# A change to a kernel

A Trainium2 kernel in Tile. Each change is traced through the code before it is run; then its result is given, and at the end why.

## The inputs

From the reference program:

~~~python
D_MODEL = 1024
BATCH = 1
SEQ = 256
DEPTH = 2
CTX_LEN = 256
GRID_W = 64
EPS = 1e-6
N_BRANCH = 4
BRANCH_W = 512
Q_BLOCK = 128
ROPE_BASE = 10000.0
MLA_HEADS = 8
MLA_NOPE = 64
MLA_ROPE = 32
MLA_V = 64
MLA_Q_RANK = 256
MLA_KV_RANK = 128
NA_HEADS = 8
NA_HEAD_DIM = 64
NA_WIN_R = 8
NA_WIN_C = 16
HY_WIDTH = 512
HY_ORDER = 2
HY_SHORT = 3
HY_EMB = 33
HY_FFN = 64
HY_TARGET = 1e-2
HY_FAST_DECAY_PCT = 0.3
HY_SLOW_DECAY_PCT = 1.5
GLA_HEADS = 4
GLA_DK = 64
GLA_DV = 128
GLA_GATE_RANK = 16
GLA_TAU = 16.0
GLA_CHUNK = 64
IN_TOTAL = (MLA_Q_RANK + MLA_KV_RANK + MLA_ROPE + MLA_HEADS * MLA_V
            + 4 * NA_HEADS * NA_HEAD_DIM + (HY_ORDER + 2) * HY_WIDTH
            + 2 * GLA_HEADS * GLA_DK + 2 * GLA_HEADS * GLA_DV + 2 * GLA_GATE_RANK
            + N_BRANCH * D_MODEL)
Z_NAMES = ('mla_z', 'na_z', 'hy_z', 'gla_z')
kernel_name = 'hybrid_parallel_mla_na_hyena_gla'
~~~

The reference program's inputs, by name, type and shape:

~~~text
x: float32 [1, 256, 1024]
c: float32 [1, 1024]
ctx: float32 [1, 256, 1024]
c_ctx: float32 [1024]
ada_w: float32 [2, 1024, 3072]
ada_b: float32 [2, 3072]
pre_g: float32 [2, 1024]
post_g: float32 [2, 1024]
w_in: float32 [2, 1024, 10688]
mla_q_norm: float32 [2, 256]
mla_w_uq: float32 [2, 256, 768]
mla_kv_norm: float32 [2, 128]
mla_w_ukv: float32 [2, 128, 1024]
na_rpb: float32 [2, 8, 15, 31]
hy_conv_w: float32 [2, 3, 1536]
hy_conv_b: float32 [2, 1536]
hy_pe_w1: float32 [2, 33, 64]
hy_pe_b1: float32 [2, 64]
hy_pe_freq: float32 [2, 2, 64]
hy_pe_w2: float32 [2, 64, 64]
hy_pe_b2: float32 [2, 64]
hy_pe_w3: float32 [2, 64, 2048]
hy_skip: float32 [2, 2, 512]
gla_wg2: float32 [2, 2, 16, 256]
gla_bg: float32 [2, 2, 256]
gla_norm: float32 [2, 128]
w_branch: float32 [2, 4, 512, 1024]
w_out: float32 [2, 1024, 1024]
~~~

## The kernel

This version passes the check below. Parts that the changes do not touch are left out, as marked.

~~~python
import math
from contextlib import ExitStack, nullcontext
import numpy as np
import concourse.bass as bass
import concourse.tile as tile
from concourse import mybir
F32 = mybir.dt.float32
F32R = mybir.dt.float32r
U8 = mybir.dt.uint8
AF = mybir.ActivationFunctionType
ALU = mybir.AluOpType
AX = mybir.AxisListType
P = 128
D = 1024
KT = D // P
# ... lines 16 to 19 left out
GRID_W = 64
EPS = 1e-6
CHUNK = 64
# ... lines 23 to 36 left out
    for name, at in (
        [(z, _start(z)) for z in Z_NAMES]
        + [(f"na_{c}", _start("na_qkv") + 512 * i) for i, c in enumerate("qkv")]
        + [(f"hy_{c}", _start("hy_proj") + 512 * i) for i, c in enumerate(("x1", "x2", "u"))]
        + [("gla_qk", _start("gla_qk")), ("gla_v", _start("gla_v"))]
        + [(f"merge{i}", _start("merge") + 512 * i) for i in range(8)]
# ... lines 43 to 53 left out
PAR = {}
# ... lines 55 to 60 left out
def _constants():
# ... lines 62 to 76 left out
    lo, hi = math.log(1e-2) / 1.5, math.log(1e-2) / 0.3
# ... lines 78 to 90 left out
    sc = 96.0 ** -0.5
# ... lines 92 to 99 left out
def _pieces(w, k, n):
    b, rows, cols = w.shape
    return w.reshape(b, rows // (k * P), k, P, cols // n, n).transpose(0, 4, 1, 3, 2, 5).reshape(b, -1)
def _layout(x, c, ctx, c_ctx, ada_w, ada_b, pre_g, post_g, w_in, mla_q_norm, mla_w_uq, mla_kv_norm, mla_w_ukv, na_rpb,
            hy_conv_w, hy_conv_b, hy_pe_w1, hy_pe_b1, hy_pe_freq, hy_pe_w2, hy_pe_b2, hy_pe_w3, hy_skip, gla_wg2, gla_bg,
            gla_norm, w_branch, w_out):
    L = DEPTH
# ... lines 107 to 129 left out
    put("q_norm", mla_q_norm.reshape(L, 2, P).transpose(0, 2, 1))
    put("kv_norm", mla_kv_norm.reshape(L, 1, P).transpose(0, 2, 1))
# ... lines 132 to 137 left out
    put("b2", np.concatenate([hy_pe_b2, hy_pe_b2], axis=1)[:, :, None])
    put("f2", np.concatenate([hy_pe_freq[:, 1]] * 2, axis=1)[:, :, None])
    d["par"] = par
    perm = np.concatenate([np.arange(8, 16), np.arange(0, 8), np.arange(24, 32), np.arange(16, 24)])
# ... lines 142 to 145 left out
    d["w_uq"] = mla_w_uq[:, :, np.concatenate(qcols)].reshape(L, 2, P, 1024).transpose(0, 2, 1, 3)
    kv = np.arange(1024).reshape(8, 128)
    d["w_ukv"] = mla_w_ukv[:, :, np.concatenate([kv[:, :64].ravel(), kv[:, 64:].ravel()])]
# ... lines 149 to 152 left out
    bias = np.full((L, 8, 4, GRID_W, 4, GRID_W), f32(-1e30))
    for r in range(4):
        for rr in range(4):
            bias[:, :, r, :, rr, :] = np.where(inside, na_rpb[:, :, rr - r + 7][:, :, dcol], f32(-1e30))
    d["na_bias"] = bias.reshape(L, 8, 2, P, 256).transpose(0, 1, 3, 2, 4)
    d["w1"] = hy_pe_w1
    d["w2"] = np.concatenate([hy_pe_w2, hy_pe_w2], axis=2)
    d["w3"] = np.concatenate([hy_pe_w3, hy_pe_w3], axis=1)
    d["skip"] = hy_skip
# ... lines 162 to 168 stand in the diff
PI_C2 = float(np.float32(TWO_PI - PI_C1))
PI_C3 = float(np.float32(TWO_PI - PI_C1 - PI_C2))
PI_MAX = 3.1415925
MAGIC = 12582912.0
ADA_AT = (6.0, 8.0, 6.0, 11.0, 15.0, 17.0, 17.5, 19.5)
WAIT = {
    "ada_sum": (1.34, 0.38),
# ... lines 176 to 179 left out
    "norm_ab": (0.16, 0.79),
    "norm_step": (1.25, 0.61),
    "filt_in": (3.1, 4.0),
    "filt_sin1": (6.0, 15.54),
    "filt_sin2": (6.0, 4.8),
    "filt_w3": (4.0, 3.22),
    "filt_step": (0.5, 0.59),
    "filt_sum": (10.0, 11.8),
    "filt_norm": (7.2, 15.6),
# ... lines 189 to 194 stand in the diff
    "latents": (10.5, 12.0),
    "latents_out": (4.21, 0.7),
    "mla_keys": (1.6, 1.78),
    "mla_v": (0.32, 0.22),
    "mla_k": (0.8, 0.5),
    "mla_q": (0.25, 0.5),
    "mla_q_out": (1.7, 1.69),
# ... lines 202 to 218 left out
    "gla_keys": (6.0, 6.0),
    "gla_kT": (0.9, 1.07),
    "gla_at": (0.5, 0.5),
    "gla_scores": (6.1, 4.0),
    "gla_o": (2.0, 0.57),
    "merged": (4.6, 3.55),
    "merged_step": (0.48, 0.0),
# ... lines 226 to 232 stand in the diff
class Block:
    def __init__(self, ctx, tc, dram, out):
        self.tc, self.nc, self.d, self.out = tc, tc.nc, dram, out
        pool = lambda name, bufs, **kw: ctx.enter_context(tc.tile_pool(name=name, bufs=bufs, **kw))
        self.const = pool("const", 1)
        self.small = pool("small", 1)
        self.hp = pool("hp", 1)
        self.mg = pool("mg", 4)
        self.raw = pool("raw", 3)
# ... lines 242 to 245 left out
        self.tp = pool("tp", 15)
# ... lines 247 to 249 left out
        self.pa = pool("pa", 4, space=bass.MemoryType.PSUM)
        self.pt = pool("pt", 2, space=bass.MemoryType.PSUM)
# ... lines 252 to 256 left out
    def spawn(self, gen, prio):
        t = Task(gen, prio, self.clock)
        i = len(self.tasks)
        while i and self.tasks[i - 1].prio > prio:
            i -= 1
        self.tasks.insert(i, t)
        return t
    def drive(self):
        while self.tasks:
            go, soon = None, None
            for t in self.tasks:
# ... lines 268 to 271 left out
                if t.ready <= self.clock:
                    go = t
                    break
                soon = t.ready if soon is None else min(soon, t.ready)
            if go is None:
                assert soon is not None, "tasks wait for one another"
# ... lines 278 to 288 left out
    def wait(self, name):
        return WAIT[name][self.l]
    def name(self, base):
        self.n += 1
        return f"{base}_{self.n}"
    def S(self, base="s", shape=(P, 512)):
        return self.s.tile(list(shape), F32, tag="s", name=self.name(base))
    def T(self, base="t", shape=(P, 512)):
        return self.tp.tile(list(shape), F32, tag="t", name=self.name(base))
# ... lines 298 to 302 left out
    def pair(self, pool, base):
        tag = "s" if pool is self.s else "t"
        return [pool.tile([P, 512], F32R, tag=tag, name=self.name(base)) for _ in range(2)]
    def G(self, base, shape=(P, 512)):
        return self.gt.tile(list(shape), F32, tag="gt", name=self.name(base))
    def t(self, cols, base="tiny"):
        return self.tiny.tile([P, cols], F32, tag=f"t{cols}", name=self.name(base))
    def ps(self, pool, base, shape=(P, 512)):
        return pool.tile(list(shape), F32, tag="ps", name=self.name(base))
    def mul(self, eng, out, a, b):
        eng.tensor_tensor(out=out, in0=a, in1=b, op=ALU.mult)
    def add(self, eng, out, a, b):
        eng.tensor_tensor(out=out, in0=a, in1=b, op=ALU.add)
    def sub(self, eng, out, a, b):
        eng.tensor_tensor(out=out, in0=a, in1=b, op=ALU.subtract)
    def stt(self, out, a, s, b, op0, op1):
        self.nc.vector.scalar_tensor_tensor(out=out, in0=a, scalar=s, in1=b, op0=op0, op1=op1)
    def ts(self, out, a, s1, op0, s2=None, op1=None, eng=None):
        kw = {} if op1 is None else {"op1": op1}
        (eng or self.nc.vector).tensor_scalar(out=out, in0=a, scalar1=s1, scalar2=s2, op0=op0, **kw)
    def mm(self, out, lhsT, rhs, start=True, stop=True, skip=False, cost=None):
        self.nc.tensor.matmul(out, lhsT, rhs, start=start, stop=stop, skip_group_check=skip)
        if cost is None:
            cols = 1
            for w in rhs.shape[1:]:
                cols *= w
            cost = cols / 2400 if rhs.dtype == F32R else 4 * max(cols, 64) / 2400
        self.clock += cost
    def mm3(self, out, l, r, start, stop):
        self.mm(out, l[0], r[0], start, False, skip=True)
        self.mm(out, l[0], r[1], False, False, skip=True)
        self.mm(out, l[1], r[0], False, stop, skip=True)
# ... lines 335 to 340 stand in the diff
        nc.gpsimd.tensor_scalar(out=m, in0=ss, scalar1=scale, scalar2=EPS, op0=ALU.mult, op1=ALU.add)
        nc.gpsimd.tensor_tensor(out=r, in0=m, in1=self.mhalf[:, :cols], op=ALU.pow)
        return r
    def split(self, hi, lo, src, lo_eng=None):
        self.nc.scalar.copy(hi, src)
        self.sub(lo_eng or self.nc.vector, lo, src, hi.bitcast(F32))
    def piece(self, src, k, n, spare=False):
        nc = self.nc
        raw = self.raw.tile([P, 1024], F32, tag="raw", name=self.name("raw"))
        nc.sync.dma_start(raw[:, : k * n], src.rearrange("(p f) -> p f", p=P))
        out = []
        m = k * n // 2
        for f in range(2):
            if spare:
                hi, lo = (t[:, :m] for t in self.pair(self.s, "w"))
            else:
                hi, lo = (self.wp.tile([P, 512], F32R, tag=tag, name=self.name(tag))[:, :m] for tag in ("wh", "wl"))
            sl = slice(f * m, (f + 1) * m)
            nc.scalar.copy(hi, raw[:, sl])
            self.sub(nc.vector, lo, raw[:, sl], hi.bitcast(F32))
            out += [[t[:, i * n : i * n + n] for t in (hi, lo)] for i in range(k // 2)]
# ... lines 362 to 365 left out
    def w_tok(self, l, name):
        return self.rows([self.w_in(l, name, i, 2, 512) for i in range(4)])
# ... lines 368 to 371 left out
    def rows(halves):
# ... lines 373 to 384 left out
        ps = self.ps(self.pmm, base)
# ... lines 386 to 391 left out
        ps = self.ps(self.pmm, "pc")
# ... lines 393 to 400 left out
    def setup(self):
        nc, d = self.nc, self.d
        C = self.const
        cc = C.tile([P, KT, 2], F32, tag="cc", name="cc")
        nc.scalar.dma_start(cc, d["cc"])
        self.par = []
        self.mhalf = C.tile([P, 4], F32, tag="mhalf", name="mhalf")
# ... lines 408 to 413 left out
        nc.scalar.activation(th, cc, AF.Tanh, scale=0.5)
# ... lines 415 to 419 left out
    def load_first(self):
        nc, d = self.nc, self.d
        C = self.const
# ... lines 423 to 429 left out
    def setup_rest(self):
        nc, d = self.nc, self.d
        C = self.const
        self.kr_tab = C.tile([P, 2, 2, 32], F32, tag="kr_tab", name="kr_tab")
        nc.sync.dma_start(self.kr_tab, d["kr_tab"])
        self.causal = C.tile([P, 2, P], U8, tag="causal", name="causal")
# ... lines 436 to 443 left out
    def pp(self, l, name, i=0, rows=P):
        o, _ = PAR[name]
        return self.par[l][:rows, o + i : o + i + 1]
    def ada_load(self, l, part, j, half, tiles):
        src = self.d["ada_w"][l, part, j, half].rearrange("p k n -> p (k n)")
# ... lines 449 to 452 left out
    def ada_raw(self):
        return [self.raw.tile([P, 1024], F32, tag="raw", name=self.name("adaw"))]
# ... lines 455 to 457 left out
    def ada_sum(self, l, part, j, rows):
        nc = self.nc
        o, _ = PAR["sel"]
        sel = self.par[l][:, o : o + 2]
        ps = self.ps(self.pt, "adat")
# ... lines 463 to 471 left out
        dst = self.ab[l][:, :, part, 2 * j : 2 * j + 2]
# ... lines 473 to 477 left out
        return self.small.tile([P, 256], F32, tag=f"rows{i}", name=self.name("rows"))
    def ada_first(self, pieces):
        for j in range(4):
            yield 0
            for part in range(2):
# ... lines 483 to 486 left out
                rows = self.ada_rows(part)
# ... lines 488 to 491 left out
    def ada_rest(self):
        for l, part in ((0, 2), (1, 0), (1, 1), (1, 2)):
            for j in range(4):
                rows = self.ada_rows(j % 2)
                for half in range(2):
                    w = self.ada_load(l, part, j, half, self.ada_raw())
                    yield self.wait("ada_load")
                    ps = self.ps(self.pa, "ada")
                    self.ada_mm(half, w, ps, True, True)
                    if half:
                        self.add(self.nc.vector, rows, rows, ps[:, 0:256])
                    else:
                        self.nc.vector.tensor_copy(rows, ps[:, 0:256])
                    yield self.wait("ada_gap")
                self.ada_sum(l, part, j, rows)
            if l == 1 and part == 1:
                self.abq[1] = 4
    def gates(self, l, streams):
        nc, d = self.nc, self.d
        out = {s: [] for s in streams}
        for half in range(2):
            sl = slice(half * 512, half * 512 + 512)
            pg = self.T("pg")
            nc.gpsimd.dma_start(pg, d["post_g"][l : l + 1, sl].to_broadcast([P, 512]))
            for s in streams:
                g = self.S("gate")
                nc.gpsimd.dma_start(g, self.gate[l][1 - s : 2 - s, sl].to_broadcast([P, 512]))
                self.mul(nc.gpsimd, g, g, pg)
                out[s].append(g)
        return out
    def norm_in(self, l, s, xt):
        nc = self.nc
        yield self.wait("norm_first" if l == 0 else "norm")
        v = 1 - s
        ab = self.ab[l]
        xn = []
        for i in range(2):
            ss = self.t(1, "ss")
            a = [self.T("xn"), self.T("xn")]
# ... lines 531 to 545 stand in the diff
            for kk in range(2):
# ... lines 547 to 552 stand in the diff
                if kk:
                    nc.scalar.activation(h32[:, kk, :], ps[:, kk, :], AF.Identity, scale=a, bias=b)
                else:
                    self.ts(h32[:, kk, :], ps[:, kk, :], a, ALU.mult, b, ALU.add)
            self.split(*self.hT(s, 2 * q, 0, 256, 2), h32, nc.vector if q % 2 else nc.gpsimd)
            self.hq[s] = q + 1
            yield self.wait("norm_step")
    def sin_of(self, ps, l, bn, fn):
# ... lines 561 to 563 left out
        self.ts(arg, ps, self.pp(l, bn), ALU.add, self.pp(l, fn), ALU.mult)
        self.ts(k, arg, 1.0 / TWO_PI, ALU.mult, MAGIC, ALU.add)
        self.ts(k, k, MAGIC, ALU.subtract)
        self.stt(r, k, -PI_C1, arg, ALU.mult, ALU.add)
        self.stt(arg, k, -PI_C2, r, ALU.mult, ALU.add)
        self.stt(r, k, -PI_C3, arg, ALU.mult, ALU.add)
        self.ts(r, r, PI_MAX, ALU.min, -PI_MAX, ALU.max)
# ... lines 571 to 580 left out
    def filter_in(self, l, n):
# ... lines 582 to 587 left out
        skip = (self.T if l else self.S)("skip")
# ... lines 589 to 596 left out
    def filters(self, l, loaded=None):
# ... lines 598 to 600 left out
        ps = self.ps(self.pa, "f1")
# ... lines 602 to 605 left out
        ps = self.ps(self.pa, "f2")
# ... lines 607 to 613 left out
        for n in range(2):
            f, ab = {}, {}
            win = win or self.window(self.T)
            skip, w3s = more[n] if more else self.filter_in(l, n)
            parts = []
            for dr in range(2):
                w3 = w3s[dr]
                hi, lo = self.F("w3h", F32R, "gh"), self.F("w3l", F32R, "gl")
# ... lines 622 to 645 left out
            sm = {}
# ... lines 647 to 651 left out
            for im in range(2):
                r = []
                for e in range(2):
                    ps = self.ps(self.pa, "hd")
                    self.mm(ps, self.dft[:, 2 * e + im, :], sm[e] if im == 0 else f[0, e])
                    t = self.F("hd")
                    self.mul(nc.vector, t, ps, rn)
                    r.append(t)
                    yield self.wait("filt_dft")
                if im == 0:
                    self.add(nc.gpsimd, r[0], r[0], skip)
                a = self.F("ha")
                self.add(nc.gpsimd, a, r[0], r[1])
                self.sub(nc.vector, r[0], r[0], r[1])
# ... lines 666 to 668 left out
    def zgate(self, l, name, outs, merge_tiles=False):
        nc = self.nc
        g = []
        lo = outs[0] * 256
        for ct in range(4):
            ps = yield from self.proj_chan(l, name, ct, outs)
            if merge_tiles:
                if ct % 2 == 0:
                    pair = self.M("zg")
                z = pair[:, ct % 2, :]
            else:
                z = self.S("zg")
            nc.scalar.activation(z[:, lo:], ps[:, lo:], AF.Tanh, scale=0.5)
            self.stt(z[:, lo:], z[:, lo:], 1.0, ps[:, lo:], ALU.add, ALU.mult)
            g.append(z)
# ... lines 684 to 728 stand in the diff
    def values(self, units, pts, v, ys, g, ct, s):
        yield lambda: all(u.done for u in units) and g() and self.filt_task.done
        py = self.ps(self.pa, "y")
        nb = 2 * len(pts[0])
        for b in range(nb):
            for h in range(2):
                self.mm(py[64 * h : 64 * h + 64, 0:256], v(b, ct * P + 64 * h, ct * P + 64 * h + 64), pts[h][b // 2][:, b % 2, :],
                        b == 0, b == nb - 1, cost=0.22)
        sl = slice(s * 256, s * 256 + 256)
        self.gated(ys, ct, py[:, 0:256], g()[ct][:, sl], sl)
        yield self.wait("values_out")
    def gated(self, ys, ct, src, g, sl):
        nc = self.nc
        y = self.T("y32")
        self.mul(nc.vector, y[:, sl], src, g)
        self.split(ys[0][ct][:, sl], ys[1][ct][:, sl], y[:, sl], nc.gpsimd)
    def latent_in(self, l, ws, streams, outs, lats):
        ps = {2 * s + i: self.ps(self.pa if s == 1 - l else self.pmm, "pa") for s in streams for i in range(2)}
        for tt, q in [(tt, q) for q in (0, 1) for tt in ps] + [(tt, q) for tt in ps for q in (2, 3)]:
# ... lines 748 to 751 left out
            for a, b in ((0, 448),) if l == 0 else ((0, 224), (224, 448)) if tt // 2 in outs else ((256, 448),):
                for kt in (2 * q, 2 * q + 1):
                    w = [t[:, a % n : a % n + b - a] for t in ws(a // n)(kt)]
                    self.mm3(ps[tt][:, a:b], self.hT(tt // 2, kt, tt % 2 * P, tt % 2 * P + P), w, kt == 0 and a != 224, kt == KT - 1)
            if q == 3:
                lats.append(self.spawn(self.latents(l, ps[tt], tt, tt // 2 in outs), 0))
    def latents(self, l, ps, tt, full):
        nc = self.nc
        s = tt // 2
        xt, kr, junk = self.T("xt"), self.T("kr"), self.T("junk")
        ss = self.t(2, "lss")
        if full:
            nc.scalar.activation(junk[:, 0:256], ps[:, 0:256], AF.Square, scale=1.0 / 16, accum_out=ss[:, 0:1])
# ... lines 765 to 772 stand in the diff
        if s == 1:
            v4 = lambda a: a.rearrange("p (h s e) -> p h s e", h=2, s=2)
            self.mul(nc.gpsimd, kr[:, 64:96], kr[:, 0:32], self.kr_tab[:, tt - 2, 0, :])
            self.mul(nc.gpsimd, v4(kr[:, 96:128]), v4(kr[:, 0:32])[:, :, ::-1, :], v4(self.kr_tab[:, tt - 2, 1, :]))
            self.add(nc.gpsimd, kr[:, 0:32], kr[:, 64:96], kr[:, 96:128])
# ... lines 778 to 794 stand in the diff
        lo = outs[0] * 256
        raw = self.ada_raw()[0]
        nc.sync.dma_start(raw, d["w_ukv"][l])
        wk = [self.pair(self.s, "wukv") for _ in range(2)]
        for i in (1, 0):
            self.split(*wk[i], raw[:, i * 512 : i * 512 + 512])
        tab = self.S("qtab", (P, 2, 256))
        nc.gpsimd.dma_start(tab, d["q_tab"])
        ks = [self.pair(self.s, "k") for _ in range(2)]
        for h, rows in ((0, slice(64, 128)), (1, slice(0, 64))):
            kh, kl = (t[rows, :] for t in ks[h])
            self.split(kh, kl, self.rotT[rows, :], nc.gpsimd)
        yield self.wait("mla_keys")
        v = []
        for tt in range(4):
            if tt % 2 == 0:
                pair = self.M("mlav")
            v.append(pair[:, tt % 2, :])
            ps = self.ps(self.pa, "mv")
            self.mm3(ps, [t[:, tt * P : tt * P + P] for t in self.ckvT], wk[1], True, True)
            nc.scalar.copy(v[tt], ps)
            yield self.wait("mla_v")
        def load_q(ct):
            raw = self.ada_raw()[0][:, 0:512]
            nc.sync.dma_start(raw.rearrange("p (b n) -> p b n", b=2), d["w_uq"][l, :, :, ct * 256 : ct * 256 + 256])
            return raw
        wq_next = load_q(0)
        for ct in range(4):
            wq = self.pair(self.tp, "wuq")
# ... lines 824 to 833 left out
            for h in range(2):
# ... lines 835 to 837 left out
                hi, lw = self.pair(self.tp, "q")
                q = self.T("q")
                if lo == 0:
                    sc = self.q_ctx[:, h : h + 1]
# ... lines 842 to 853 left out
        for tt in range(4):
# ... lines 855 to 858 left out
    def na_qk(self, l, outs, qs, ks):
        nc = self.nc
        lo = outs[0] * 256
        for ct in range(4):
            yield lambda: self.na_ct >= ct - 2
            for streams, dst, scale in ((outs, qs, 0.125), ((0, 1), ks, 1.0)):
                ps = yield from self.proj_chan(l, "na_q" if dst is qs else "na_k", ct, streams)
                a = streams[0] * 256
                hi, lw = self.pair(self.s, "qk")
# ... lines 868 to 870 left out
    def na(self, l, outs, qs, ks, v, g, ys):
        nc, d = self.nc, self.d
        for ct in range(4):
            self.na_ct = ct
            bias = []
# ... lines 876 to 883 left out
    def short_conv(self, l, which, ps, ct, outs, keep=False):
        nc = self.nc
        lo = outs[0] * 256
# ... lines 887 to 914 left out
    def hyena_gate(self, l, outs, g):
        lo = outs[0] * 256
# ... lines 917 to 923 left out
    def hyena(self, l, outs, u, x1, g2, ys):
        nc = self.nc
        for n in range(2):
            H = []
# ... lines 928 to 931 left out
            for s in outs:
                ua, ub = [], []
                for im in range(2):
                    po = self.ps(self.pa, "uo")
# ... lines 936 to 947 left out
                for k, uu in enumerate((ua, ub)):
                    e1, e2 = (nc.vector, nc.gpsimd) if k == 0 else (nc.vector, nc.vector)
                    hr, hi = H[2 * k], H[2 * k + 1]
# ... lines 951 to 973 left out
                else:
                    sl = slice(s * 256, s * 256 + 256)
                    for ct in range(4):
                        ps = self.ps(self.pt, "yc")
                        for e in range(2):
                            for im in range(2):
                                self.mm(ps[:, e * P : e * P + P], pq[e][im][:, ct * P : ct * P + P], self.dft[:, 4 + 2 * e + im, :],
# ... lines 981 to 983 left out
                        self.mul(nc.vector, tv(y[:, sl]), ps[:, 0:256].rearrange("p (e j) -> p e j", e=2), tv(g2[ct][:, sl]))
                        self.split(ys[0][ct][:, sl], ys[1][ct][:, sl], y[:, sl], nc.gpsimd)
# ... lines 986 to 988 left out
    def gla_in(self, l, outs):
        nc = self.nc
        lo = outs[0] * 256
        q, k = [], []
        for ct in range(4):
            ps = yield from self.proj_chan(l, "gla_qk", ct, outs if ct < 2 else (0, 1))
            t = self.S("gqk")
            if ct < 2:
                nc.scalar.activation(t[:, lo:], ps[:, lo:], AF.Copy, scale=0.125)
                q.append(t)
            else:
                nc.scalar.copy(t, ps)
                k.append(t)
        v = yield from self.tok_values(l, "gla_v")
        return q, k, v
    def gla(self, l, outs, qkv, g, ys):
# ... lines 1005 to 1018 stand in the diff
                self.ts(mx, ps, bg, ALU.add, 0.0, ALU.max)
                self.sub(nc.vector, mx, mn, mx)
                la[p, r], es[p, r] = mn, mx
                yield self.wait("gla_logit")
        last = None
        for f, bias in ((AF.Exp, 0.0), (AF.Ln, 1.0)):
            for e in es.values():
                with self.tc.issue_after(last) if last is not None else nullcontext():
                    i = nc.scalar.activation(e, e, f, bias=bias)
                last = i.ins if hasattr(i, "ins") else i
# ... lines 1029 to 1056 stand in the diff
            yield self.wait("gla_turn")
        yield self.wait("gla_out")
    def gla_dir(self, p, r, outs, la, q, k, v, o):
        nc = self.nc
        lo = outs[0] * 256
        flip = (lambda a: a) if r == 0 else (lambda a: a[:, ::-1])
        order = list(range(8)) if r == 0 else [3, 2, 1, 0, 7, 6, 5, 4]
        mid, last = (31, 63) if r == 0 else (32, 0)
        b = self.T("gb")
        nc.vector.tensor_tensor_scan(out=flip(b), data0=self.scan_mask, data1=flip(la), initial=0.0, op0=ALU.mult, op1=ALU.add)
        bv = b.rearrange("p (c t) -> p c t", t=CHUNK)
# ... lines 1068 to 1070 left out
        self.sub(nc.gpsimd, fe, bl, bm)
        if r == 0:
            self.add(nc.gpsimd, fe[:, 0:7], fe[:, 0:7], bm[:, 1:8])
        else:
            self.add(nc.gpsimd, fe[:, 1:8], fe[:, 1:8], bm[:, 0:7])
            self.add(nc.gpsimd, fe[:, 0:1], fe[:, 0:1], bm[:, 7:8])
        f = self.t(8, "ff")
        nc.scalar.activation(f, fe, AF.Exp, scale=1.0 / 16)
        self.sub(nc.vector, bv, bv, bm.unsqueeze(2).to_broadcast([P, 8, CHUNK]))
        eq, kt_ = b, self.T("ktl")
# ... lines 1081 to 1091 stand in the diff
            self.tr(ps[:, tt, :], kt_[:, tt * P : tt * P + P])
        kT = self.T("kT", (P, 4, P))
        nc.scalar.copy(kT, ps)
        yield self.wait("gla_kT")
        kv = [self.ps(self.pt, "kv0"), self.ps(self.pt, "kv1")]
        for par in range(2):
            for c in order[:-1]:
                if c % 2 != par:
                    continue
                rows = slice(64 * par, 64 * par + 64)
                for h in range(2):
                    self.mm(kv[par][64 * h : 64 * h + 64, (c // 2) * P : (c // 2) * P + P], kT[rows, c // 2, h * 64 : h * 64 + 64],
                            v(c // 2, (2 * p + h) * P, (2 * p + h) * P + P)[rows], cost=0.11)
        st = {}
        u = None
        sbufs = [self.T("st", (P, 4, P)) if n // 4 in [i // 4 for i, c in enumerate(order) if i and c // 4 in outs] else None for n in (0, 4)]
        ut = self.T("ut", (P, 4, P))
        for n, c in enumerate(order[:-1]):
            src = kv[c % 2][:, (c // 2) * P : (c // 2) * P + P]
            un = ut[:, n % 4, :]
            if u is None:
                nc.vector.tensor_copy(un, src)
            else:
                self.stt(un, u, f[:, order[n - 1] : order[n - 1] + 1], src, ALU.mult, ALU.add)
            u = un
            nxt = order[n + 1]
            if nxt // 4 in outs:
# ... lines 1119 to 1160 stand in the diff
        for s in outs:
            for t in range(2):
                ps = yield from self.tok(w, self.hT, KT, s, t, "pj")
                gates[s, t] = self.G("gt")
                self.nc.scalar.activation(gates[s, t], ps, AF.Tanh, scale=0.5)
        return gates
    def branch_w(self, l, i, c):
        return self.rows([self.piece(self.d["w_branch"][l, i, c, j], 2, 512) for j in range(2)])
    def merge_one(self, w, s, t, c, g, ys, merged, first, eng=None):
        lhs = lambda s, kt, a, b: [y[kt][:, s * 256 + a : s * 256 + b] for y in ys]
        ps = yield from self.tok(w, lhs, 4, s, t, "br")
        dst = merged[s, c][:, t, :]
        if first:
            self.stt(dst, g, 1.0, ps, ALU.add, ALU.mult)
        else:
            self.stt(g, g, 1.0, ps, ALU.add, ALU.mult)
            self.add(eng or self.nc.gpsimd, dst, dst, g)
    def turn_merged(self, s, half, merged, mT):
# ... lines 1179 to 1183 left out
        hi, lo = mT[s]
        for i in range(2):
            ps = self.ps(self.pt, "mt", (P, 4, P))
            for kk in range(4):
                self.tr(ps[:, kk, :], merged[s, half][:, i, kk * P : kk * P + P])
            hv, lv = hi[:, 4 * half : 4 * half + 4, i * P : i * P + P], lo[:, 4 * half : 4 * half + 4, i * P : i * P + P]
            nc.scalar.activation(hv, ps, AF.Copy, scale=0.25)
            self.stt(lv, ps, 0.25, hv.bitcast(F32), ALU.mult, ALU.subtract)
            yield self.wait("merged_step")
        yield self.wait("merged_out")
    def project_out(self, l, streams, mT, turns, gate):
        nc, d = self.nc, self.d
        ws = {half: self.rows([self.piece(d["w_out"][l, half, j], 2, 512, half == 1) for j in range(4)]) for half in (1, 0)}
        for s in streams:
            o = {}
            for i in range(2):
                tt = 2 * s + i
                ss = self.t(2, "pss")
                x = [self.T("x") for _ in range(2)]
                for half in range(2):
                    nc.gpsimd.dma_start(x[half], (d["xin"] if l == 0 else self.xres)[tt][:, half * 512 : half * 512 + 512])
                if i == 0:
                    ps = {half: self.ps(self.pmm, "wo") for half in (1, 0)}
                for step in (0, 1) if i == 0 else ((0, 1),):
                    for half in (1, 0):
                        if i:
                            ps[half] = self.ps(self.pmm, "wo")
                        for k in (step,) if i == 0 else step:
                            yield lambda: turns[s, k].done
                            for kt in range(4 * k, 4 * k + 4):
                                self.mm3(ps[half], [t[:, kt, i * P : i * P + P] for t in mT[s]], ws[half](kt), kt == 0, kt == KT - 1)
                                yield 0
                        if i == 0 and step == 0:
                            continue
                        if i == 0:
                            o[half] = self.M("o")
                        junk = self.T("junk")
# ... lines 1221 to 1228 stand in the diff
                    self.stt(y, y, r, x[half], ALU.mult, ALU.add)
                    if l == DEPTH - 1:
                        nc.sync.dma_start(self.out[i][:, sl], y)
                    elif s == 1:
                        nc.gpsimd.dma_start(self.xres[tt][:, sl], y)
            if l < DEPTH - 1:
                self.spawn(self.norm_in(l + 1, s, [o[0], o[1]]), 0)
    def layer(self, l, ws):
        nc, d = self.nc, self.d
        self.l = l
        outs = (0, 1) if l < DEPTH - 1 else (1,)
# ... lines 1240 to 1246 stand in the diff
            ws = lambda c: w
        else:
            halves = {c: self.rows(self.w_latent(l, (2 * c, 2 * c + 1))) for c in (1, 0)}
            ws = halves.get
        for g in ((0, 1),) if l == 0 else ((1,), (0,)):
            a = self.spawn(self.latent_in(l, ws, g, outs, lats), 0)
            if g[0] in outs:
                yield lambda: a.done
        gz = {}
        ys = self.ytiles()
        def start_mla():
            yield lambda: len(lats) == 4 and all(t.done for t in lats)
            yield from self.mla(l, outs, lambda: gz.get("mla"), ys)
        mla = self.spawn(start_mla(), 1)
        gz["mla"] = yield from self.zgate(l, "mla_z", outs, True)
        qkv = yield from self.gla_in(l, outs)
        if l == 0:
            self.rest = self.spawn(self.ada_rest(), 2)
        gates = yield from self.gate_list(l, 0, (0,), outs)
        yield lambda: mla.done
        for s in outs:
            for half in range(2):
                merged[s, half] = self.M("merged")
        box = {}
        yield from self.merge_list(l, 0, (0,), gates, ys, merged, True)
        gla = self.spawn(self.gla(l, outs, qkv, lambda: gz.get("gla"), box), 1)
# ... lines 1273 to 1298 left out
        self.units, self.pvs = [], []
# ... lines 1300 to 1327 left out
    def main(self):
        nc, d = self.nc, self.d
        self.setup()
        self.h, self.ht, self.hq, self.abq, self.aq = {}, {}, [0, 0], [0, 0], 0
# ... lines 1332 to 1339 left out
        xt = {}
# ... lines 1341 to 1380 left out
~~~

## The check

Each version is built for the chip and then run in the instruction-level simulator with its race detector on. The run must end, and the outputs must be finite and agree with the reference within bounds. A version can fail by a data race, a semaphore race, a deadlock, NaN or inf, wrong values, a read of memory that it has not written, or a refusal by the build. The simulator fills memory that was never written with NaN and refuses most reads of bytes that still belong to an earlier tile. Tile gives a tile its slot at its first write; tiles of one tag take their slots in the order in which the code first writes them, while other ready work may be reordered; a deadlock over slots is found when the kernel is built.

## Change 1, to the kernel above

~~~diff
--- before.py
+++ after.py
@@ -162,7 +162,7 @@
     wg = np.zeros((L, 32, 2, 2, P), f32)
     for r in range(2):
         wg[:, 16 * r : 16 * r + 16, r] = gla_wg2[:, r].reshape(L, 16, 2, P)
-    d["wg2"] = wg
+    d["wg2"] = np.concatenate([wg] * 3, axis=1)
     return {k: np.ascontiguousarray(v) for k, v in d.items()}
 TWO_PI = 2.0 * math.pi
 PI_C1 = 6.28125
@@ -189,6 +189,7 @@
     "filt_dft": (0.1, 0.5),
     "filt_out": (1.82, 4.9),
     "probs": (5.63, 6.4),
+    "probs2": (7.2, 7.6),
     "probs_out": (1.36, 1.13),
     "values_out": (1.14, 5.3),
     "latent_in": (1.5, 1.5),
@@ -226,7 +227,6 @@
     "merged_out": (1.6, 1.44),
     "norm_first": (2.15, 8.0),
 }
-UNITS = (3, 3)
 class Task:
     def __init__(self, gen, prio, ready):
         self.gen, self.prio, self.ready, self.cond, self.done = gen, prio, ready, None, False
@@ -335,6 +335,11 @@
     def tr(self, out, in_):
         self.nc.tensor.transpose(out, in_, self.ident)
         self.clock += 0.107
+    def rstd_of(self, halves, s1):
+        r = self.t(1, "rstd")
+        self.ts(s1, halves[:, 0:1], halves[:, 1:2], ALU.add, 1.0 / D, ALU.mult)
+        self.ts(r, s1, EPS, ALU.add, -0.5, ALU.pow, eng=self.nc.gpsimd)
+        return r
     def rstd(self, ss, cols, scale=1.0):
         nc = self.nc
         m, r = self.t(cols, "ms"), self.t(cols, "rstd")
@@ -531,15 +536,14 @@
             ss2 = self.t(2, "ss2")
             for j in range(2):
                 nc.scalar.activation(a[j], xt[j][:, i, :], AF.Square, accum_out=ss2[:, j : j + 1])
-            self.add(nc.vector, ss, ss2[:, 0:1], ss2[:, 1:2])
-            r = self.rstd(ss, 1, 1.0 / D)
+            r = self.rstd_of(ss2, ss)
             for j in range(2):
                 self.ts(a[j], xt[j][:, i, :], r, ALU.mult)
             xn.append(a)
         self.h_alloc(l, s)
         yield self.wait("norm_turn")
         for q in range(4):
-            if self.abq[l] <= q:
+            if s == 0 and self.abq[l] <= q:
                 yield lambda: self.abq[l] > q
                 yield self.wait("norm_ab")
             ps = self.ps(self.pt, "ht", (P, 2, 256))
@@ -547,6 +551,9 @@
                 kt = 2 * q + kk
                 for i in range(2):
                     self.tr(ps[:, kk, i * P : i * P + P], xn[i][kt // 4][:, (kt % 4) * P : (kt % 4) * P + P])
+            if self.abq[l] <= q:
+                yield lambda: self.abq[l] > q
+                yield self.wait("norm_ab")
             h32 = self.T("h32", (P, 2, 256))
             for kk in range(2):
                 a, b = (ab[:, v, i, 2 * q + kk : 2 * q + kk + 1] for i in (1, 0))
@@ -684,45 +691,52 @@
         return g
     def ytiles(self):
         return ([self.F("gh", F32R, "gh") for _ in range(4)], [self.F("gl", F32R, "gl") for _ in range(4)])
-    def unit(self, q, k, nk, bias, pt):
-        nc = self.nc
-        ps = self.ps(self.pa, "sc")
-        self.mm3(ps[:, :nk], q, k, True, True)
-        if bias is not None:
-            self.add(nc.vector, ps[:, 256:512], ps[:, 256:512], bias)
-        mx, sm, rs = self.t(1, "mx"), self.t(1, "sm"), self.t(1, "rs")
-        nc.vector.tensor_reduce(out=mx, in_=ps[:, :nk], axis=AX.X, op=ALU.max, negate=True)
-        p = self.T("p")
-        nc.scalar.activation(p[:, :nk], ps[:, :nk], AF.Exp, bias=mx, scale=1.0, accum_out=sm)
-        nc.vector.reciprocal(rs, sm)
-        self.ts(p[:, :nk], p[:, :nk], rs, ALU.mult)
-        yield self.wait("probs")
+    def unit(self, qk, nk, bias, pts):
+        nc = self.nc
+        nh = len(qk)
+        ps = [self.ps(self.pa, "sc") for _ in qk]
+        for i, (a, b) in enumerate(((0, 0), (0, 1), (1, 0))):
+            for h, (q, k) in enumerate(qk):
+                self.mm(ps[h][:, :nk], q[a], k[b], i == 0, i == 2, skip=True, cost=nk / 2400 / nh)
+        ps_, p = [], []
+        for h in range(nh):
+            if bias is not None:
+                self.add(nc.vector, ps[h][:, 256:512], ps[h][:, 256:512], bias[h])
+            mx, sm, rs = self.t(1, "mx"), self.t(1, "sm"), self.t(1, "rs")
+            nc.vector.tensor_reduce(out=mx, in_=ps[h][:, :nk], axis=AX.X, op=ALU.max, negate=True)
+            p.append(self.T("p"))
+            nc.scalar.activation(p[h][:, :nk], ps[h][:, :nk], AF.Exp, bias=mx, scale=1.0, accum_out=sm)
+            ps_.append((sm, rs))
+        for h, (sm, rs) in enumerate(ps_):
+            nc.vector.reciprocal(rs, sm)
+            self.ts(p[h][:, :nk], p[h][:, :nk], rs, ALU.mult)
+        yield self.wait("probs" if nh == 1 else "probs2")
         nb = nk // P
-        pp = self.ps(self.pt, "pt", (P, 4, P))
-        for b in range(nb):
-            self.tr(pp[:, b, :], p[:, b * P : b * P + P])
-        for b in range(0, nb, 2):
-            if b:
-                nc.vector.tensor_copy(pt[b // 2], pp[:, b : b + 2, :])
-            else:
-                nc.scalar.copy(pt[b // 2], pp[:, b : b + 2, :])
+        for h in range(nh):
+            pp = self.ps(self.pt, "pt", (P, 4, P))
+            for b in range(nb):
+                self.tr(pp[:, b, :], p[h][:, b * P : b * P + P])
+            for b in range(0, nb, 2):
+                if b:
+                    nc.vector.tensor_copy(pts[h][b // 2], pp[:, b : b + 2, :])
+                else:
+                    nc.scalar.copy(pts[h][b // 2], pp[:, b : b + 2, :])
         yield self.wait("probs_out")
     def attention(self, outs, qk, v, bias, ys, g, ct):
+        groups, most = (((0,), (1,)), 3) if bias is None else (((0, 1),), 2)
         last = None
         for s in outs:
             nk = 256 if s == 0 else 512
-            units, pts = [], []
-            for h in range(2):
-                pt = [self.T("pt", (P, 2, 256)) for _ in range(nk // 256)]
-                for i in range(2):
-                    yield lambda: sum(not u.done for u in self.units) < UNITS[self.l]
-                    q, k = qk(h, s * 256 + i * P, nk)
-                    u = self.spawn(self.unit(q, k, nk, bias[h][:, i, :] if s == 1 and bias is not None else None,
-                                             [t[:, :, i * P : i * P + P] for t in pt]), 0)
-                    self.units = [w for w in self.units if not w.done] + [u]
-                    units.append(u)
-                    yield 0
-                pts.append(pt)
+            units = []
+            pts = [[self.T("pt", (P, 2, 256)) for _ in range(nk // 256)] for h in range(2)]
+            for hs, i in ((hs, i) for hs in groups for i in range(2)):
+                yield lambda: sum(not u.done for u in self.units) < most
+                u = self.spawn(self.unit([qk(h, s * 256 + i * P, nk) for h in hs], nk,
+                                         [bias[h][:, i, :] for h in hs] if s == 1 and bias is not None else None,
+                                         [[t[:, :, i * P : i * P + P] for t in pts[h]] for h in hs]), 0)
+                self.units = [w for w in self.units if not w.done] + [u]
+                units.append(u)
+                yield 0
             last = self.spawn(self.values(units, pts, v, ys, g, ct, s), 0)
             self.pvs.append(last)
         return last
@@ -765,8 +779,10 @@
         else:
             nc.gpsimd.memset(ss[:, 0:1], 1.0)
         nc.scalar.activation(junk[:, 256:384], ps[:, 256:384], AF.Square, scale=128 ** -0.5, accum_out=ss[:, 1:2])
-        r = self.rstd(ss, 2)
-        nc.vector.tensor_copy(kr[:, 0:64], ps[:, 384:448])
+        r = self.t(2, "rstd")
+        self.ts(r, ss, EPS, ALU.add, -0.5, ALU.pow, eng=nc.gpsimd)
+        nc.vector.tensor_copy(kr[:, 0:32], ps[:, 384:416])
+        nc.vector.tensor_copy(kr[:, 128:224].rearrange("p (r e) -> p r e", r=3), ps[:, 416:448].unsqueeze(1).to_broadcast([P, 3, 32]))
         if full:
             self.ts(xt[:, 0:256], ps[:, 0:256], r[:, 0:1], ALU.mult)
         self.ts(xt[:, 256:384], ps[:, 256:384], r[:, 1:2], ALU.mult)
@@ -778,17 +794,20 @@
         nc.gpsimd.tensor_copy(xt[:, 384:512].rearrange("p (r e) -> p r e", r=4), kr[:, 0:32].unsqueeze(1).to_broadcast([P, 4, 32]))
         yield self.wait("latents")
         sl = slice(tt * P, tt * P + P)
-        pp = self.ps(self.pt, "lat", (P, 4, P))
+        pp = self.ps(self.pa, "lat", (P, 4, P))
         for b in range(0 if full else 2, 4):
             self.tr(pp[:, b, :], xt[:, b * P : b * P + P])
-        for b, dst, g in [(b, self.cqT[b], self.pp(l, "q_norm", b)) for b in range(2) if full] + [(2, self.ckvT, self.pp(l, "kv_norm"))]:
-            hi, lo = (t[:, sl] for t in dst)
-            nc.scalar.activation(hi, pp[:, b, :], AF.Copy, scale=g)
-            self.stt(lo, pp[:, b, :], g, hi.bitcast(F32), ALU.mult, ALU.subtract)
+        parts = [(b, self.cqT[b], self.pp(l, "q_norm", b)) for b in range(2) if full] + [(2, self.ckvT, self.pp(l, "kv_norm"))]
+        for b, dst, g in parts:
+            nc.scalar.activation(dst[0][:, sl], pp[:, b, :], AF.Copy, scale=g)
         nc.scalar.copy(self.rotT[:, sl], pp[:, 3, :])
+        for b, dst, g in parts:
+            self.stt(dst[1][:, sl], pp[:, b, :], g, dst[0][:, sl].bitcast(F32), ALU.mult, ALU.subtract)
         pg = self.ps(self.pt, "glrp")
-        self.tr(pg[:32, 0:P], kr[:, 32:64])
-        nc.scalar.copy(self.glrT[:32, sl], pg[:32, 0:P])
+        self.tr(pg[:96, 0:P], kr[:, 128:224])
+        g = self.glrT[:96, sl]
+        nc.scalar.copy(g, pg[:96, 0:P])
+        self.sub(nc.vector, g[64:96], pg[64:96, 0:P], g[64:96].bitcast(F32))
         yield self.wait("latents_out")
     def mla(self, l, outs, g, ys):
         nc, d = self.nc, self.d
@@ -1005,14 +1024,17 @@
         nc, d = self.nc, self.d
         q, k, v = qkv
         lo = outs[0] * 256
-        wg = self.T("wg2", (P, 2, 2, P))
-        nc.gpsimd.dma_start(wg[:32], d["wg2"][l])
+        raw = self.T("wg2", (P, 2, 2, P))
+        nc.gpsimd.dma_start(raw[:96], d["wg2"][l])
+        wg = self.tp.tile([P, 2, 2, P], F32R, tag="t", name=self.name("wg"))
+        nc.scalar.copy(wg[:96], raw[:96])
+        self.sub(nc.vector, wg[32:64], raw[32:64], wg[32:64].bitcast(F32))
         yield self.wait("gla_in")
         la, es = {}, {}
         for p in range(2):
             for r in range(2):
                 ps = self.ps(self.pa, "lg")
-                self.mm(ps, wg[:32, r, p, :], self.glrT[:32, :])
+                self.mm(ps, wg[:96, r, p, :], self.glrT[:96, :])
                 mn, mx = self.S("mn"), self.T("ee")
                 bg = self.pp(l, "bg", 2 * r + p)
                 self.ts(mn, ps, bg, ALU.add, 0.0, ALU.min)
@@ -1029,28 +1051,30 @@
         for key, e in es.items():
             self.sub(nc.gpsimd, la[key], la[key], e)
         yield self.wait("gla_decay")
-        o = {tt: self.S("glao") for tt in range(2 * outs[0], 4)}
+        o = [self.S("glao", (P, 4, P)) for _ in range(4)]
         for p in range(2):
             ts_ = []
             for r in range(2):
                 ts_.append(self.spawn(self.gla_dir(p, r, outs, la[p, r], q[p], k[p], v, o), 0))
                 yield self.wait("gla_dir")
             yield lambda: all(t.done for t in ts_)
-        ss = {}
-        for tt in o:
-            sq, ss[tt] = self.T("osq"), self.t(4, "oss")
-            nc.scalar.activation(sq, o[tt], AF.Square)
-            nc.vector.tensor_reduce(out=ss[tt], in_=sq.rearrange("p (h e) -> p h e", h=4), axis=AX.X, op=ALU.add)
-        for tt in o:
-            rs = self.rstd(ss[tt], 4, 1.0 / P)
-            ov = o[tt].rearrange("p (h e) -> p h e", h=4)
-            self.mul(nc.vector, ov, ov, rs.unsqueeze(2).to_broadcast([P, 4, P]))
+        t0 = 2 * outs[0]
+        nt = 4 - t0
+        ss = []
+        for h in range(4):
+            sq = self.T("osq", (P, 4, P))
+            ss.append(self.t(4, "oss"))
+            nc.scalar.activation(sq[:, t0:], o[h][:, t0:], AF.Square)
+            nc.vector.tensor_reduce(out=ss[h][:, :nt], in_=sq[:, t0:], axis=AX.X, op=ALU.add)
+        for h in range(4):
+            rs = self.rstd(ss[h][:, :nt], nt, 1.0 / P)
+            self.mul(nc.vector, o[h][:, t0:], o[h][:, t0:], rs.unsqueeze(2).to_broadcast([P, nt, P]))
         yield self.wait("gla_norm")
         yield lambda: g() is not None
         for h in range(4):
             ps = self.ps(self.pt, "ot")
-            for tt in o:
-                self.tr(ps[:, tt * P : tt * P + P], o[tt][:, h * P : h * P + P])
+            for tt in range(t0, 4):
+                self.tr(ps[:, tt * P : tt * P + P], o[h][:, tt, :])
             y = self.T("y32")
             self.stt(y[:, lo:], ps[:, lo:], self.pp(l, "gla_norm"), g()[h][:, lo:], ALU.mult, ALU.mult)
             self.split(ys[0][h][:, lo:], ys[1][h][:, lo:], y[:, lo:], nc.gpsimd)
@@ -1081,11 +1105,8 @@
         nc.scalar.activation(kt_, b, AF.Exp, scale=-1.0 / 16)
         self.mul(nc.vector, kt_, kt_, k)
         nc.scalar.activation(eq[:, lo:], b[:, lo:], AF.Exp, scale=1.0 / 16)
-        qp = [self.T("qp"), self.T("qp")]
-        for h in range(2):
-            z, w = slice(64 * (1 - h), 64 * (1 - h) + 64), slice(64 * h, 64 * h + 64)
-            nc.gpsimd.memset(qp[h][z, lo:], 0.0)
-            self.mul(nc.vector, qp[h][w, lo:], q[w, lo:], eq[w, lo:])
+        qt = self.T("qp")
+        self.mul(nc.vector, qt[:, lo:], q[:, lo:], eq[:, lo:])
         yield self.wait("gla_keys")
         ps = self.ps(self.pt, "ktp", (P, 4, P))
         for tt in range(4):
@@ -1119,42 +1140,45 @@
                 s_ = sbufs[(n + 1) // 4][:, (n + 1) % 4, :]
                 self.ts(s_, u, f[:, c : c + 1], ALU.mult, eng=nc.gpsimd)
                 st[nxt] = s_
-        ats = {}
-        for s in outs:
-            at = ats[s] = self.T("at", (P, 2, 2, P))
-            nc.gpsimd.memset(at, 0.0)
-            ps = self.ps(self.pa, "atp", (P, 2, 2, P))
-            for i in range(2):
-                tt = 2 * s + i
+        tts = [2 * s + i for s in outs for i in range(2)]
+        t0 = tts[0]
+        ps = [self.ps(self.pa, "atp", (P, 4, CHUNK)) for _ in range(2)]
+        at = [self.T("at", (P, 4, P)) for _ in range(2)]
+        for h in range(2):
+            nc.gpsimd.memset(at[h][:, t0:], 0.0)
+        for tt in tts:
+            for h in range(2):
+                rows = slice(64 * h, 64 * h + 64)
+                for cc in range(2):
+                    t = slice(tt * P + 64 * cc, tt * P + 64 * cc + 64)
+                    self.mm(ps[h][64 * cc : 64 * cc + 64, tt, :], kt_[rows, t], qt[rows, t], cost=0.035)
+        for h in range(2):
+            for cc in range(2):
+                rows = slice(64 * cc, 64 * cc + 64)
+                nc.vector.copy_predicated(at[h][rows, t0:, 64 * cc : 64 * cc + 64],
+                                          self.causal[rows, r, 64 * cc : 64 * cc + 64].unsqueeze(1).to_broadcast([64, len(tts), 64]),
+                                          ps[h][rows, t0:, :])
+        yield self.wait("gla_at")
+        yield self.wait("gla_scores")
+        po = [self.ps(self.pa, "go", (P, 4, P)) for _ in range(2)]
+        for tt in tts:
+            for h in range(2):
+                self.mm(po[h][:, tt, :], at[h][:, tt, :], v(tt, (2 * p + h) * P, (2 * p + h) * P + P), tt == t0, False, skip=True)
+        for tt in tts:
+            for cc in range(2):
+                c = 2 * tt + cc
+                if c not in st:
+                    continue
                 for h in range(2):
-                    self.mm(ps[:, i, h, :], kt_[:, tt * P : tt * P + P], qp[h][:, tt * P : tt * P + P])
-            nc.vector.copy_predicated(at.rearrange("p i h t -> p (i h) t"), self.causal[:, r, :].unsqueeze(1).to_broadcast([P, 4, P]),
-                                      ps.rearrange("p i h t -> p (i h) t"))
-            yield self.wait("gla_at")
-        yield self.wait("gla_scores")
-        for s in outs:
-            at = ats[s]
-            po = self.ps(self.pa, "go", (P, 2, 2, P))
-            for i in range(2):
-                tt = 2 * s + i
-                for h in range(2):
-                    self.mm(po[:, i, h, :], at[:, i, h, :], v(tt, (2 * p + h) * P, (2 * p + h) * P + P), i == 0 and h == 0, False, skip=True)
-            for i in range(2):
-                tt = 2 * s + i
-                for cc in range(2):
-                    c = 2 * tt + cc
-                    if c not in st:
-                        continue
-                    for h in range(2):
-                        self.mm(po[64 * cc : 64 * cc + 64, i, h, :], qp[h][:, c * CHUNK : c * CHUNK + CHUNK], st[c], False, True, skip=True)
-            for i in range(2):
-                dst = o[2 * s + i][:, 2 * p * P : 2 * p * P + 2 * P]
-                src = po[:, i].rearrange("p h t -> p (h t)")
-                if r == 0:
-                    nc.scalar.copy(dst, src)
-                else:
-                    self.add(nc.vector, dst, dst, src)
-            yield self.wait("gla_o")
+                    rows = slice(64 * h, 64 * h + 64)
+                    self.mm(po[h][64 * cc : 64 * cc + 64, tt, :], qt[rows, c * CHUNK : c * CHUNK + CHUNK], st[c][rows], False, True, skip=True, cost=0.06)
+        for h in range(2):
+            dst, src = o[2 * p + h][:, t0:], po[h][:, t0:]
+            if r == 0:
+                nc.scalar.copy(dst, src)
+            else:
+                self.add(nc.vector, dst, dst, src)
+        yield self.wait("gla_o")
     def merge_gates(self, l, i, c, outs):
         w = self.w_tok(l, f"merge{2 * i + c}")
         gates = {}
@@ -1221,8 +1245,7 @@
                         nc.scalar.activation(junk, ps[half], AF.Square, accum_out=ss[:, half : half + 1])
                         self.mul(nc.vector, o[half][:, i, :], ps[half], gate[s][half])
                 s1 = self.t(1, "ss")
-                self.add(nc.vector, s1, ss[:, 0:1], ss[:, 1:2])
-                r = self.rstd(s1, 1, 1.0 / D)
+                r = self.rstd_of(ss, s1)
                 for half in (1, 0):
                     sl = slice(half * 512, half * 512 + 512)
                     y = o[half][:, i, :]
@@ -1240,7 +1263,7 @@
         merged = {}
         self.units, self.pvs = [], []
         self.cqT = [self.pair(self.s, "cqT"), self.pair(self.s, "cqT")]
-        self.ckvT, self.rotT, self.glrT = self.pair(self.s, "ckvT"), self.S("rotT"), self.S("glrT")
+        self.ckvT, self.rotT, self.glrT = self.pair(self.s, "ckvT"), self.S("rotT"), self.s.tile([P, 512], F32R, tag="s", name=self.name("glrT"))
         lats = []
         if l == 0:
             w = self.rows(ws)
~~~

### Trace

1. The hunks in order.
- `d["wg2"]` is tiled to 96 rows.
- `WAIT` gains `probs2`, and `UNITS` is removed.
- `rstd_of` is added and used in `norm_in` and `project_out`.
- `norm_in`: for stream 1 the `abq` wait moves behind the transposes, while a `pt` bank is held.
- `unit` takes one or two heads, with two `pa` banks, and `attention` groups the heads.
- `latents`: power by `tensor_scalar`, three copies of the gate latents in `kr[:, 128:224]`, the `lat` tile moved from `pt` to `pa`, 96 rows of `glrT`.
- `gla`: `wg` in F32R over 96 rows, and `o` indexed by head.
- `gla_dir`: one `qt`, 64-row matmuls, `atp` and `po` one bank per head.
- `layer`: `glrT` becomes F32R under tag `s`.

2. Gate product. `kr[:, 128:224]` gets columns 416:448 three times. The tile has 512 columns, and the rope scratch ends at 128, so nothing overlaps. After `self.tr(pg[:96, 0:P], kr[:, 128:224])`, rows 0-31, 32-63 and 64-95 hold the same g. The copy rounds all of them, and the subtraction turns rows 64-95 into g minus its rounded value. In `wg`, rows 0-31 are high, 32-63 low and 64-95 high. The sum is Wh·gh + Wl·gh + Wh·gl, the same three terms as `mm3`. All 96 rows of all four column blocks are written, because `start_mla` waits for four finished `lats`, and `gla` is spawned after `mla.done`. DMA, copy and subtraction write `raw[:96]`, `wg[:96]` and `wg[32:64]` before the matmul reads them.

3. Operands of those instructions. `wg[32:64]` and `raw[32:64]` both start in quadrant 1, so the differing-quadrant hazard of the Trainium skill's VectorE page does not arise. For `g[64:96]` one input is PSUM and one SBUF, which keeps to one PSUM tensor input. Both in-place subtractions read and write the same elements in the same order. Both matmul operands are F32R. K=96 starts at partition 0. This closes.

4. `rstd_of`. `s1 = (h0 + h1)·(1/D)`, then `(s1 + EPS)^-0.5`. The old form was `ss/D + EPS` raised to `mhalf`, so the value is the same. A pointer scalar beside an immediate already occurs in `self.ts(mn, ps, bg, ALU.add, 0.0, ALU.min)`. GpSimd already runs `ALU.pow` in `tensor_tensor` and add/mult in `tensor_scalar`; both operands here are SBUF. Whether the builder takes pow as an immediate operation on that engine is not settled by a printed line, so a small risk stays. In `latents`, `ss` is already scaled by the Square activations, so scale 1 is right.

5. `norm_in`: can the held bank deadlock? `pt` has 2 slots. Stream 1 at q holds `ht` while waiting for `self.abq[l] > q`, and the task that raises `abq` calls `ada_sum`, which needs `adat` from `pt`. Live tiles are then ht plus adat, 2. If stream 0 also held an `ht` the total would be 3 and the build would deadlock, but `if s == 0 and self.abq[l] <= q` stops stream 0 before it allocates. Once past that, the second test is false for it, since `abq` only grows, so it holds nothing over a yield. `gla_dir` takes two `pt` banks (`kv0`, `kv1`), but layer 0's GLA needs h of both streams, so the first norm has ended. For layer 1, `norm_in` of each stream is spawned inside `project_out` of layer 0, after that stream's `merged` work. The `ab` columns are still read only after the wait. This closes as far as printed.

6. `unit`. For two heads the order is (0,0),(0,1),(1,0) on head 0 and head 1 alternately, with start at i=0 and stop at i=2. Each head has its own `pa` bank. The heads may lie on different row tiles, and the PSUM page forbids concurrent row tiles in one bank; `ps = [self.ps(self.pa, "sc") for _ in qk]` separates them. All reads of both banks precede `yield`, so no bank is held over a yield. The bias adds columns 256:512 per head as before, and is None for s=0. Each `pp` is written and copied out before the next one is needed.

7. `attention`. For MLA, groups are (0,),(1,), limit 3. For NA the group is (0,1), limit 2. For s=1, i=0 then 1, each unit gets `pts[h]` slices at `i*P`; together they fill both 128-column halves. `values` indexes `pts[h][b // 2]` with the same layout. Live `p` tiles rise from 3 to at most 4 for NA. The tag `t` has 15 slots; 4 `p` and 4 `pts` of the current s make 8, and an outstanding `values` adds 4 for 12. The lines of `na` that bound older ones and load the bias are left out, so this total cannot be completed.

8. `latents` in `pa`. In layer 0 `latent_in` holds two `pa` tiles (tt 2 and 3). `lat` is a third, taken and read without a yield. One more held by `filters` would give 4, within 4 slots. In layer 1 the second stream set uses `pa` likewise. The lines of `filters` that show its holding are left out. Reordered stt operations read `dst[0]` after the copy has written it.

9. `gla_dir` scores. `qt[:, lo:]` is written and columns from `t0*P = lo` are read. For layer 1, t0=2 and lo=256, which agree. `kt_[rows, t]` against `qt[rows, t]` is [64,64] at tile (64h, 64cc). Zero padding is not needed because only the head's rows contract. Row tile h always writes bank `ps[h]`, so different row tiles never share a bank. Each matmul starts and stops itself; clearing bits does not touch data. `copy_predicated` covers diagonal 64-blocks with mask, data and output all at partition 64cc and shape [64, len(tts), 64]. The off-diagonal blocks are zero from `memset`. Was the old mask wider? Decay restarts per 64 tokens and the state matmuls add the other chunks, so a passing mask is diagonal by blocks.

10. `po`. For t0 `start` is true and clears one bank; `(P,4,P)` is 512 fp32, exactly one bank. Later tt overwrite with bits clear and set them. State matmuls with start False then add on set bits; `st[c][rows]` holds head h because kv was written at `64 * h`. Missing `c` (0 forward, 3 backward) is skipped. Bank `po[h]` sees only row tile h and the 128-row matmuls, which use those rows too. Two `atp` or two `po` banks are taken and drained before a yield.

11. `o`. The r=0 direction copies and r=1 adds. Could r=1 come first and read unwritten bytes? Both pass the same waits, r=0 is spawned earlier at the same priority, and `spawn` keeps it ahead in the list, so r=1 cannot overtake. Index `2 * p + h` reaches all four heads, and `t0:` is the only part written or read. The sum over the last axis gives [P, nt], and the transposes take `o[h][:, tt, :]`. In layer 1 the `s` tiles for `o` rise from 2 to 4, as in layer 0; the size of that pool is left out. `qp` falls by one tile, and `wg` adds one.

12. Weighing. No certain fault was found. The riskiest new access is the bank held in `norm_in`, closed by the `s == 0` guard. Next come the per-head row tiles, closed by separate banks. What remains are slot totals in pools with unprinted lines and the immediate pow on GpSimd. The forecast is that the version passes, with a slot deadlock the likeliest alternative.

Verdict before the run: it passes the check (chance of passing: 80 in 100).

### Result

The version was refused by the build.

~~~text
AssertionError: tensor_scalar on nc.gpsimd: op0=add and op1=pow must each be one of bypass, add, subtract, mult, max, min, is_equal, is_gt, is_ge, is_le, is_lt, the Pool engine's TENSOR_SCALAR op set (neuron-cc: NCC_IXCG966 "Instruction engine check failed (Pool)"; a bit-vector op pair is a Vector-engine-only form there, NCC_IBIR766). not_equal and the bit-vector ops run on nc.vector.tensor_scalar; divide, pow, mod and abs_max on neither engine's tensor_scalar
  line 281, in drive: r = next(go.gen)
  line 539, in norm_in: r = self.rstd_of(ss2, ss)
  line 341, in rstd_of: self.ts(r, s1, EPS, ALU.add, -0.5, ALU.pow, eng=self.nc.gpsimd)
  line 322, in ts: (eng or self.nc.vector).tensor_scalar(out=out, in0=a, scalar1=s1, scalar2=s2, op0=op0, **kw)
~~~

## Why change 1 failed

Another version passed the same check. Against the failing version:

~~~diff
--- before.py
+++ after.py
@@ -335,10 +335,10 @@
     def tr(self, out, in_):
         self.nc.tensor.transpose(out, in_, self.ident)
         self.clock += 0.107
-    def rstd_of(self, halves, s1):
-        r = self.t(1, "rstd")
-        self.ts(s1, halves[:, 0:1], halves[:, 1:2], ALU.add, 1.0 / D, ALU.mult)
-        self.ts(r, s1, EPS, ALU.add, -0.5, ALU.pow, eng=self.nc.gpsimd)
+    def rstd_of(self, halves):
+        m, r = self.t(1, "ms"), self.t(1, "rstd")
+        self.ts(m, halves[:, 0:1], halves[:, 1:2], ALU.add, EPS, ALU.add)
+        self.nc.gpsimd.tensor_tensor(out=r, in0=m, in1=self.mhalf[:, :1], op=ALU.pow)
         return r
     def rstd(self, ss, cols, scale=1.0):
         nc = self.nc
@@ -531,12 +531,11 @@
         ab = self.ab[l]
         xn = []
         for i in range(2):
-            ss = self.t(1, "ss")
             a = [self.T("xn"), self.T("xn")]
             ss2 = self.t(2, "ss2")
             for j in range(2):
-                nc.scalar.activation(a[j], xt[j][:, i, :], AF.Square, accum_out=ss2[:, j : j + 1])
-            r = self.rstd_of(ss2, ss)
+                nc.scalar.activation(a[j], xt[j][:, i, :], AF.Square, scale=D ** -0.5, accum_out=ss2[:, j : j + 1])
+            r = self.rstd_of(ss2)
             for j in range(2):
                 self.ts(a[j], xt[j][:, i, :], r, ALU.mult)
             xn.append(a)
@@ -780,7 +779,9 @@
             nc.gpsimd.memset(ss[:, 0:1], 1.0)
         nc.scalar.activation(junk[:, 256:384], ps[:, 256:384], AF.Square, scale=128 ** -0.5, accum_out=ss[:, 1:2])
         r = self.t(2, "rstd")
-        self.ts(r, ss, EPS, ALU.add, -0.5, ALU.pow, eng=nc.gpsimd)
+        m = self.t(2, "ms")
+        self.ts(m, ss, EPS, ALU.add)
+        nc.gpsimd.tensor_tensor(out=r, in0=m, in1=self.mhalf[:, :2], op=ALU.pow)
         nc.vector.tensor_copy(kr[:, 0:32], ps[:, 384:416])
         nc.vector.tensor_copy(kr[:, 128:224].rearrange("p (r e) -> p r e", r=3), ps[:, 416:448].unsqueeze(1).to_broadcast([P, 3, 32]))
         if full:
@@ -1242,10 +1243,9 @@
                         if i == 0:
                             o[half] = self.M("o")
                         junk = self.T("junk")
-                        nc.scalar.activation(junk, ps[half], AF.Square, accum_out=ss[:, half : half + 1])
+                        nc.scalar.activation(junk, ps[half], AF.Square, scale=D ** -0.5, accum_out=ss[:, half : half + 1])
                         self.mul(nc.vector, o[half][:, i, :], ps[half], gate[s][half])
-                s1 = self.t(1, "ss")
-                r = self.rstd_of(ss, s1)
+                r = self.rstd_of(ss)
                 for half in (1, 0):
                     sl = slice(half * 512, half * 512 + 512)
                     y = o[half][:, i, :]
~~~

The message names the rule: on `nc.gpsimd`, each op of a `tensor_scalar` must come from a fixed list, and `pow` is legal in `tensor_scalar` on neither the Pool nor the Vector engine. The change adds `self.ts(r, s1, EPS, ALU.add, -0.5, ALU.pow, eng=self.nc.gpsimd)` in `rstd_of`. `norm_in` calls `rstd_of` at `r = self.rstd_of(ss2, ss)`, and the builder stops there, at the first such instruction it meets while `drive` runs the tasks. The same form stands a second time, in `latents`: `self.ts(r, ss, EPS, ALU.add, -0.5, ALU.pow, eng=nc.gpsimd)`. It would be refused by the same rule; not run.

The kernel before the change kept the two apart. Its `rstd` does mult and add in `tensor_scalar`, and takes the power by `nc.gpsimd.tensor_tensor(out=r, in0=m, in1=self.mhalf[:, :cols], op=ALU.pow)`.

The repair returns to that form in both places: an add by `self.ts` on the Vector engine, then `tensor_tensor` with `self.mhalf`. The factor 1/D moves into the Square activation as `scale=D ** -0.5`, which is squared to 1/D, so the mean is unchanged. The illegal instruction is gone, which is a cure and not a silenced check.

On a chip. The build refuses this version, so no program exists and nothing reaches a chip.

The trace in hindsight. Step 4 went wrong. It wrote that "GpSimd already runs `ALU.pow` in `tensor_tensor` and add/mult in `tensor_scalar`" and left the new combination as "a small risk". A legal op in one instruction was taken as a hint of legality in another. The printed `rstd` was the sign: its `tensor_scalar` already uses both ops for mult and add, and the power that follows spends a constant tile `mhalf` on the exponent -0.5, where a second `tensor_scalar` with an immediate would have needed no tile. The list itself stands in the message. Having found a new instruction form that no passing line used, the trace should have followed it as the first suspect, in both places, and not weighed it below slot totals. Step 12 ranked a slot deadlock as the likeliest failure, ahead of this one.

Step 10 says that each later `tt` finds its bits clear; that holds, since the start at `tt == t0` clears the bits of the whole bank and each `tt` writes its own columns. Step 6's "All reads of both banks precede `yield`" also holds.

To carry over. When a change folds a power into `tensor_scalar`, check the op against that instruction's own op set; the same op in `tensor_tensor` on the same engine shows nothing, and a passing helper that uses a constant tile for the exponent is a warning.
